# A change to a kernel

A Trainium2 kernel in raw Bass. Each change is traced through the code before it is run; then its result is given, and at the end why.

## The inputs

From the reference program:

~~~python
D_MODEL = 1024
BATCH = 1
SEQ = 512
DEPTH = 1
S5_GROUPS = 16
S5_GROUP_DIM = 16
S5_WIDTH = S5_GROUPS * S5_GROUP_DIM
S5_STATE = 64
S5_DT_MIN = 1e-3
S5_DT_MAX = 1e-1
MLSTM_HEADS = 4
MLSTM_HEAD_DIM = 96
MLSTM_WIDTH = MLSTM_HEADS * MLSTM_HEAD_DIM
MLSTM_CHUNK = 128
CONV_WIDTH = 4
FOX_HEADS = 6
FOX_HEAD_DIM = 64
FOX_WIDTH = FOX_HEADS * FOX_HEAD_DIM
FOX_BLOCK = 128
N_BRANCHES = 3
FFN_HIDDEN = -(-8 * D_MODEL // (3 * 256)) * 256
EPS = 1e-6
IN_SIZES = (S5_WIDTH,
            MLSTM_WIDTH,
            MLSTM_WIDTH,
            MLSTM_WIDTH,
            MLSTM_HEADS,
            MLSTM_HEADS,
            FOX_WIDTH,
            FOX_WIDTH,
            FOX_WIDTH,
            FOX_HEADS,
            N_BRANCHES * D_MODEL)
N_IN = S5_WIDTH + 3 * MLSTM_WIDTH + 2 * MLSTM_HEADS + 3 * FOX_WIDTH + FOX_HEADS + N_BRANCHES * D_MODEL
kernel_name = 'hybrid_s5_mlstm_fox_adaln'
~~~

The reference program's inputs, by name, type and shape:

~~~text
x: float32 [1, 512, 1024]
c: float32 [1, 1024]
mod_w: float32 [1, 1024, 6144]
mod_b: float32 [1, 6144]
norm1_g: float32 [1, 1024]
norm2_g: float32 [1, 1024]
w_in: float32 [1, 1024, 5646]
b_in: float32 [1, 5646]
s5_a_re: float32 [1, 16, 64]
s5_a_im: float32 [1, 16, 64]
s5_log_dt: float32 [1, 16]
s5_b_re: float32 [1, 16, 64, 16]
s5_b_im: float32 [1, 16, 64, 16]
s5_c_re: float32 [1, 16, 16, 64]
s5_c_im: float32 [1, 16, 16, 64]
s5_d: float32 [1, 256]
s5_w_glu: float32 [1, 256, 256]
mlstm_conv_w: float32 [1, 4, 384]
mlstm_conv_b: float32 [1, 384]
mlstm_wq: float32 [1, 4, 96, 96]
mlstm_wk: float32 [1, 4, 96, 96]
mlstm_norm_g: float32 [1, 384]
w_up_s5: float32 [1, 256, 1024]
w_up_mlstm: float32 [1, 384, 1024]
w_up_fox: float32 [1, 384, 1024]
w_out: float32 [1, 1024, 1024]
ffn_w1: float32 [1, 1024, 2816]
ffn_w3: float32 [1, 1024, 2816]
ffn_w2: float32 [1, 2816, 1024]
final_g: float32 [1024]
~~~

## The kernel

This version passes the check below. Parts that the changes do not touch are left out, as marked.

~~~python
import math
from contextlib import ExitStack
import concourse.bass as bass
from concourse import mybir
F32 = mybir.dt.float32
F32R = mybir.dt.float32r
I32 = mybir.dt.int32
ALU = mybir.AluOpType
ACT = mybir.ActivationFunctionType
AX = mybir.AxisListType
P = 128
D = 1024
KB = D // P
L = 512
# ... lines 15 to 20 left out
MH, MD = 4, 96
MW = MH * MD
FH, FD = 6, 64
FW = FH * FD
# ... lines 25 to 33 left out
OFF_MF = OFF_MI + MH
OFF_FQ = OFF_MF + MH
# ... lines 36 to 56 left out
def bcast(ap, n):
    return ap.unsqueeze(2).broadcast_to([ap.shape[0], ap.shape[1], n])
def build(nc, x, c, mod_w, mod_b, norm1_g, norm2_g, w_in, b_in, a_re, a_im, log_dt, b_re, b_im,
# ... lines 60 to 62 left out
    with es:
        base = (nc.sbuf_base + 127) // 128 * 128
        KiB = 1024
        def at(name, shape, dt, kib):
            return nc.alloc_sbuf_tensor_at(name, shape, dt, offset=base + int(kib * KiB))
# ... lines 68 to 77 left out
        ident = sm("ident", [P])
# ... lines 79 to 99 left out
        sel = sm("sel", [10], F32R)
# ... lines 101 to 104 left out
        emt = sm("emt", [NT, MH])
        mden = sm("mden", [2, NT])
        mrms = sm("mrms", [NT * MH])
        nmx = sm("nmx", [2])
# ... lines 109 to 116 left out
        modA = at("modA", [P, 4, 2 * D], F32, 7)
        raw = at("raw", [P, 4, KB, P], F32, 39)
        wlo = at("wlo", [P, 4, KB, P], F32R, 39)
        whi = at("whi", [P, 3, KB, P], F32R, 55)
        gates = at("gates", [P, 24, L], F32, 67)
        whi_3 = at("whi_3", [P, KB, P], F32R, 67)
        tab_c = at("tab_c", [P, NS5, P], F32, 115)
        tab_s = at("tab_s", [P, NS5, P], F32, 71)
        sst = at("sst", [P, 2, NS5, P], F32, 75)
        hkr = at("hkr", [P, NS5, P], F32, 83)
        dall = at("dall", [P, 2, NS5, 5, 32], F32, 87)
        uj = at("uj", [P, 2, 4, P], F32, 97)
        pq = at("pq", [P, 2, L], F32, 97)
        u4 = at("u4", [P, NS5, P], F32, 101)
        rsc = at("rsc", [P, 2, L], F32, 105)
        g4 = at("g4", [P, NS5, P], F32, 107)
        pp = at("pp", [P, 2, L], F32, 111)
        pb = at("pb", [P, 2, L], F32, 111)
        xnT = at("xnT", [P, KB, L], F32, 99)
        hs = at("hs", [P, 2, L], F32, 121)
        xtok = at("xtok", [P, NT, D], F32, 115)
        y5 = at("y5", [P, 2, 4, P], F32, 115)
        cx = at("cx", [P, 3, L], F32, 119)
        khi = at("khi", [P, 3, L], F32R, 119)
        mqk = at("mqk", [P, 3, L], F32, 125)
        hall = at("hall", [P, NT, MW], F32, 125)
        ym_hi = at("ym_hi", [P, 3, L], F32R, 125)
        X = 131
        wqk = at("wqk", [P, 12, MD], F32, X)
        wglu = at("wglu", [P, 2, S5W], F32, X + 11.5)
        pm = at("pm", [P, 1280], F32, X + 6.5)
        vtmp = at("vtmp", [P, 2, L], F32, X + 6.5)
        tmpa = at("tmpa", [P, 2, L], F32, X + 6.5)
        ctmp = at("ctmp", [P, L], F32, X + 11.5)
        tpos = at("tpos", [P, P], F32, X + 11.5)
        bT = at("bT", [P, 2, NS5, P], F32, X + 13.5)
# ... lines 153 to 159 stand in the diff
        msq = at("msq", [P, NT, MW], F32, Z)
        hm = at("hm", [P, 3, L], F32, Z)
        mo = at("mo", [P, 3, L], F32, Z + 6.125)
        vf = at("vf", [P, NT, FW], F32, Z + 12.125)
        qhi = at("qhi", [P, 3, L], F32R, Z + 18.125)
        qf = at("qf", [P, 3, L], F32, Z + 24.125)
        qlo = at("qlo", [P, 3, L], F32R, Z + 24.125)
        kf = at("kf", [P, 3, L], F32, Z + 30.125)
        klo = at("klo", [P, 3, L], F32R, Z + 30.125)
        fz = at("fz", [36, L], F32, Z + 30.125)
        rt = at("rt", [36, L], F32, Z + 32.125)
        lf = at("lf", [10, L], F32, Z + 34.125)
        modB = at("modB", [P, 4, 2 * D], F32, Z)
        fcum = at("fcum", [10, L], F32, Z + 36.125)
        rows1 = at("rows1", [P, P], F32, Z + 36.125)
        rows2 = at("rows2", [P, P], F32, Z + 36.625)
        negm = at("negm", [MH, L], F32, Z + 38.125)
        bsrc = at("bsrc", [P, 2, NS5, GD], F32, Z + 38.125)
        bbar = at("bbar", [P, 2, NS5, GD], F32, Z + 39.125)
        nft = at("nft", [P, 2, L], F32R, Z + 40.125)
        negr = at("negr", [36, L], F32R, Z + 42.125)
        bx = at("bx", [P, 2, NS5, GD], F32, Z + 40.125)
        by = at("by", [P, 2, NS5, GD], F32, Z + 41.125)
        dy = at("dy", [P, 2, NS5, 32], F32, Z + 40.125)
        dx = at("dx", [P, 2, NS5, 32], F32, Z + 44.125)
        cdup = at("cdup", [P, 2, 2, 2, NST], F32, Z + 42.125)
        fo = at("fo", [P, FW], F32, Z + 44.125)
        tmpp = at("tmpp", [P, L], F32, Z + 44.125)
        modrow = at("modrow", [1, 2, 512], F32, Z + 32.125)
        assert Z + 46.125 <= 207.5
        fox = at("fox", [P, 3, L], F32, X + 6)
# ... lines 191 to 205 stand in the diff
        htm2 = at("htm2", [P, 4, L], F32, 131)
        whi4 = at("whi4", [P, 4, KB, P], F32R, 55)
        a_hi = at("a_hi", [P, NF, L], F32R, 71)
        a_lo = at("a_lo", [P, NF, L], F32R, 71 + 44)
        sil = at("sil", [P, 2, L], F32, 159)
        aa = at("aa", [P, 2, L], F32, 163)
        sq2 = at("sq2", [P, 2, L], F32, 159)
        sqa2 = at("sqa2", [P, L], F32, 163)
        gfin = at("gfin", [P, D], F32, 167)
        x1g = at("x1g", [P, KB, L], F32, XT)
        otok = at("otok", [P, NT, D], F32, 71)
        assert 171 <= XT
        ps = [es.enter_context(nc.psum_tensor(f"bank{i}", [P, 512], F32)) for i in range(8)]
        s_const = sem("constants_ready")
        s_zero = sem("zeroed_for_dma")
        s_rows = sem("rows2_loaded")
        s_rows1 = sem("rows1_loaded")
        s_ldt = sem("log_dt_repeated")
        s_x = [sem(f"x_loaded{i}") for i in range(NT)]
        s_mod0 = [sem(f"mod_first_loaded{i}") for i in range(KB)]
        s_small = sem("small_weights_loaded")
        s_s5w = sem("s5_weights_loaded")
        w_loaded = [sem(f"w_loaded{i}") for i in range(4)]
        w_hi = sem("w_hi_ready")
        w_lo = sem("w_lo_ready")
        w_mm = sem("w_chunk_multiplied")
        act_step = sem("act_step")
        dve_step = sem("dve_step")
        pool_step = sem("pool_step")
        s_t3 = sem("s5_exponent_ready")
        s_mag = sem("s5_decay_ready")
        t_rows = sem("rows_transposed")
        t_cols = sem("columns_copied")
        s_cf = sem("silu_c_ready")
        s_modd = sem("mod_first_summed_dve")
# ... lines 241 to 288 left out
        s_rows_m = sem("m_rows_in_parts")
# ... lines 290 to 312 left out
        s_nft = sem("fox_forget_rows")
# ... lines 314 to 316 left out
        s_ft = sem("fox_p_transposed")
# ... lines 318 to 321 left out
        s_foc = sem("fox_out_copied")
        s_yhi = sem("branch_hi")
# ... lines 324 to 362 left out
        row = 0
        for v, n in ((norm1_g, 8), (norm2_g, 8), (mod_b, 48), (b_in[0:OFF_MI], 11), (b_in[OFF_FQ:OFF_FF], 9),
                     (b_in[OFF_G:NIN], 24), (None, 12), (conv_b, 3), (norm_g, 3), (s5_d, 2)):
            ROWS1.append((conv_w.rearrange("t (i n) -> (t i) n", n=P) if v is None else row_view(v, n), n, row))
            row += n
        assert row == P
# ... lines 369 to 379 left out
        PE_COLS = ((1280, 1792), (1792, 2048))
# ... lines 381 to 385 left out
        MQK_AT = [18 + 3 * h for h in range(MH)]
# ... lines 387 to 397 left out
        def _(sp_):
# ... lines 399 to 414 left out
            for q, src in enumerate((c_re, c_im)):
# ... lines 416 to 419 left out
            for c0, n, at0 in ((OFF_MF, MH, 0), (OFF_FF, FH, MH), (OFF_MI, MH, 32)):
# ... lines 421 to 424 left out
            for q, src in enumerate((wq, wk)):
                for e, (h, _, p0, p1, d0) in enumerate(HEAD_PARTS):
                    sp_.dma_start(wqk[p0:p1, 6 * q + e, :], src[h, d0:d0 + p1 - p0, :]).then_inc(s_small, 16)
            for s in range(4, NA):
                sp_.wait_ge(w_mm, s - 3)
                if s == S_F:
                    for c0, n, at0 in ((OFF_MF, MH, 0), (OFF_FF, FH, MH), (OFF_MI, MH, 32)):
# ... lines 432 to 473 left out
            sp_.dma_start(gfin[:], final_g.rearrange("(a n) -> a n", a=1).broadcast_to([P, D])).then_inc(s_gf, 16)
# ... lines 475 to 497 left out
        def _(pool):
            steps = [0]
            nc.gpsimd.memset(ident[:], 0.0).then_inc(s_const, 1)
# ... lines 501 to 503 left out
            nc.gpsimd.affine_select(out=ident[:], in_=ident[:], compare_op=ALU.not_equal, fill=1.0, base=0,
# ... lines 505 to 513 left out
            def link(ins):
                steps[0] += 1
                ins.then_inc(pool_step, 1)
                pool.wait_ge(pool_step, steps[0])
# ... lines 518 to 527 left out
            def decay():
# ... lines 529 to 531 left out
                ts(c_(PK), c_(PK), MAGIC, None, ALU.subtract)
# ... lines 533 to 552 left out
            for h in range(MH):
# ... lines 554 to 567 left out
            for k in H2_POOL:
                pool.wait_ge(s_hf, k + 1)
                T(h_lo[:, k], htm2[:, k % 4], h_hi[:, k].bitcast(F32), ALU.subtract).then_inc(s_hlop, 1)
# ... lines 571 to 579 left out
        def _(act):
            steps = [0]
            def link(ins):
                steps[0] += 1
                ins.then_inc(act_step, 1)
                act.wait_ge(act_step, steps[0])
# ... lines 586 to 589 left out
            act.dma_start(rows2[104:112, :].rearrange("i (j n) -> i j n", n=32),
                          s5_d.rearrange("(i n) -> i n", n=32).unsqueeze(1).broadcast_to([NS5, 4, 32])
# ... lines 592 to 602 left out
            A(rstd[:], ssq[:], ACT.Sqrt, bias=epst[:, 0:1], scale=1.0 / D).then_inc(s_std, 1)
# ... lines 604 to 606 left out
            def tables():
# ... lines 608 to 610 left out
                A(tab_c[:], tab_c[:], ACT.Sin, bias=halfpi[:, 0:1], scale=-TURN).then_inc(s_tab, 1)
# ... lines 612 to 620 left out
            def evac(s):
# ... lines 622 to 624 left out
                if kind == "f":
                    act.wait_ge(s_small, 16 * 15)
                    A(fz[:], src[0:36, :], ACT.Identity, bias=fbias[0:36, 0:1]).then_inc(s_evac, 1)
# ... lines 628 to 630 left out
                if kind == "u":
                    A(uj[:, i], src[:].rearrange("p (c j) -> p j c", j=4), ACT.Identity, bias=b).then_inc(s_evac, 1)
                elif kind in ("mqk", "fk"):
                    dst = {"mqk": mqk, "fk": kf}[kind]
                    A(dst[:, i], src[:], ACT.Identity, bias=b).then_inc(s_evac, 1)
                elif kind in ("mv", "fv"):
# ... lines 637 to 639 left out
                    A(vtmp[:, v % 2], src[:], ACT.Identity, bias=b).then_inc(s_evac, 1)
                elif kind == "mo":
                    act.wait_ge(s_halfb, 4)
                    A(mo[:, i], src[:], ACT.Tanh, bias=hb[:, 24 + i:25 + i], scale=0.5).then_inc(s_evac, 1)
                elif kind == "fq":
                    A(qf[:, i], src[:], ACT.Identity, bias=bq8[:, i:i + 1], scale=FD ** -0.5).then_inc(s_evac, 1)
                    act.wait_ge(s_evac, s + 1)
                    A(qhi[:, i], qf[:, i], ACT.Copy).then_inc(s_qhi, 1)
                else:
                    if i == 0:
                        act.wait_ge(s_ymm, 2)
                    if i == 12:
                        act.wait_ge(s_slabd, 4 * KB)
                    if i == 20:
                        act.wait_ge(s_mcol, 4)
                    if i == 22:
                        act.wait_ge(s_y5, 2)
                    A(gates[:, i], src[:], ACT.Tanh, bias=hb[:, i:i + 1], scale=0.5).then_inc(s_evac, 1)
            def v_copy(v):
                act.wait_ge(s_vt, v + 1)
                src = ps[6][:].rearrange("p (t n) -> p t n", n=P)
                if v >= 3:
                    A(vf[:, :, (v - 3) * P:(v - 2) * P], src, ACT.Copy).then_inc(s_vc, 1)
                    return
                if v == 0:
                    act.wait_ge(s_mod1, 2)
                cuts = sorted({v * P, (v + 1) * P} | {m for m in range(0, MW, MD) if v * P < m < (v + 1) * P})
                for c0, c1 in zip(cuts, cuts[1:]):
                    h, d0 = divmod(c0, MD)
                    ins = A(vm[:, :, h, d0:d0 + c1 - c0], src[:, :, c0 - v * P:c1 - v * P], ACT.Copy)
                ins.then_inc(s_vc, 1)
            def fox_k_hi(i):
                act.wait_ge(s_mqk, MH)
                act.wait_ge(s_evac, A_CHUNKS.index(("fk", i)) + 1)
                A(khi[:, i], kf[:, i], ACT.Copy).then_inc(s_khi, 1)
            def fox_copy(n):
                t, h = divmod(n, FH)
                act.wait_ge(s_ft, n + 1)
                if n >= 2:
                    act.wait_ge(s_fv, n - 1)
                A(pt[:, n % 2, 0:P * (t + 1)], ps[5][:, 0:P * (t + 1)], ACT.Copy).then_inc(s_fc, 1)
# ... lines 681 to 692 stand in the diff
                A(yf_hi[:, :, t * P:(t + 1) * P], fox[:, :, t * P:(t + 1) * P], ACT.Copy).then_inc(s_yhi, 1)
            def row_copy(n):
                act.wait_ge(s_mrow, n + 1)
                ln = PE_COLS[n][1] - PE_COLS[n][0]
                A(modrow[:, n, 0:ln], ps[4 + n][0:1, 0:ln], ACT.Copy).then_inc(s_mrowc, 1)
            for k in range(KB):
                act.wait_ge(s_xt, k + 1)
                A(xnT[:, k], ps[k % 4][:], ACT.Copy).then_inc(s_xnc, 1)
            row_copy(0)
            row_copy(1)
            hi(0)
            hi(1)
            for k in range(KB):
                act.wait_ge(s_modc, 2 + 2 * (k // 4))
                b, g = modc[:, k:k + 1], gs1[:, k:k + 1]
                if k % 2:
                    if k >= 3:
                        act.wait_ge(s_hlo, k - 1)
                    A(hs[:, 1], xnT[:, k], ACT.Identity, bias=b, scale=g).then_inc(s_hs, 1)
                A(h_hi[:, k], xnT[:, k], ACT.Identity, bias=b, scale=g).then_inc(s_hhi, 1)
            hi(2)
            hi(3)
            for t in range(1, S_F1):
                if t >= 4:
                    hi(t)
                if 3 <= t < NA + 3:
                    evac(t - 3)
                if 11 <= t < 17:
                    v_copy(t - 11)
                if t == 7:
                    tables()
                if t == B_AT + 3:
                    act.wait_ge(s_bt, 4)
                    for g in range(4):
                        q, ut = divmod(g, 2)
                        A(bT[:, q, 4 * ut:4 * ut + 4, :].rearrange("p a b -> p (a b)"), ps[BT_BANK[g]][:],
                          ACT.Copy).then_inc(s_btc, 1)
                    blocks = bpad[:].rearrange("n q i j g p -> n (q i) j (g p)")
                    A(blocks[:, :, 0:3], blocks[:, :, 3:4].broadcast_to([P, 16, 3, 32]), ACT.Copy).then_inc(s_brep, 1)
# ... lines 732 to 740 left out
                if t == 16:
                    link(A(lf[:], fz[0:10, :], ACT.Abs))
                    link(A(lf[:], lf[:], ACT.Exp, scale=-1.0))
                    A(lf[:], lf[:], ACT.Ln, bias=1.0).then_inc(s_ln, 1)
                if t == 20:
                    act.wait_ge(s_gt, 1)
                    A(emt[:], gt[:, :, 32:36], ACT.Exp).then_inc(s_emt, 1)
# ... lines 748 to 758 left out
                for h in range(MH):
# ... lines 760 to 768 left out
                    if t == a + 5:
                        for j in range(NT):
                            w = pm[:, PJ[j]:PJ[j] + L - P * j]
                            act.wait_ge(s_md, NT * h + j + 1)
                            A(w, w, ACT.Exp).then_inc(s_me, 1)
# ... lines 774 to 778 left out
                if t == 36:
                    act.wait_ge(s_mvar, 1)
                    A(mrms[:], mrms[:], ACT.Sqrt, bias=epst[:, 0:1], scale=1.0 / MD).then_inc(s_mstd, 1)
                if t == 38:
                    act.wait_ge(s_y5, 2)
                    act.wait_ge(s_ms, NT * MH)
# ... lines 785 to 813 left out
                if 0 <= n < KB:
                    for m in ([n - 1] if n else []) + ([n] if n == KB - 1 else []):
                        act.wait_ge(s_sum, 2 * (m + 1))
                        A(m_hi[:, m], mt[m % 2][:, 0], ACT.Copy, scale=0.5).then_inc(s_mhi, 1)
# ... lines 818 to 841 left out
            A(rstd[:], ps[5][:, 0:NT], ACT.Sqrt, bias=epst[:, 0:1], scale=1.0 / D).then_inc(s_std, 1)
            act.wait_ge(w_loaded[(S_F1 + 2) % 4], SLOT_LOADS[S_F1 + 2])
            A(whi4[:, (S_F1 + 2) % 4], raw[:, (S_F1 + 2) % 4], ACT.Copy).then_inc(w_hi, 1)
            for k in range(KB):
                b = modc[:, 24 + k:25 + k]
                act.wait_ge(s_h2, k + 1)
                if k in H2_POOL:
                    A(htm2[:, k % 4], htmp[:, k % 4], ACT.Identity, bias=b)
                A(h_hi[:, k], htmp[:, k % 4], ACT.Identity, bias=b).then_inc(s_hf, 1)
# ... lines 851 to 896 left out
            A(rstd[:], ps[6][:, 8:8 + NT], ACT.Sqrt, bias=epst[:, 0:1], scale=1.0 / D).then_inc(s_std, 1)
# ... lines 898 to 902 left out
        def _(dve):
            V = nc.vector
            steps = [0]
            def link(ins):
                steps[0] += 1
                ins.then_inc(dve_step, 1)
                dve.wait_ge(dve_step, steps[0])
# ... lines 910 to 925 left out
            def vectors():
# ... lines 927 to 930 left out
                V.tensor_scalar(bq8[:], vec[:, fq0:fq0 + 3], FD ** -0.5, None, ALU.mult).then_inc(s_halfb, 1)
# ... lines 932 to 945 left out
            def exact_exp(o, src):
# ... lines 947 to 949 left out
                ts(c_(KQ), c_(KQ), MAGIC, None, ALU.subtract)
# ... lines 951 to 964 left out
            ts(c_(KQ), c_(KQ), MAGIC, None, ALU.subtract)
# ... lines 966 to 978 left out
            def angles(i):
                r = tab_c[:, i]
                ts(r, tpos[:], sp[:, THP, i:i + 1], MAGIC, ALU.mult, ALU.add)
                ts(r, r, MAGIC, None, ALU.subtract)
                stt(r, tpos[:], f_hi[:, i:i + 1], r, ALU.mult, ALU.subtract)
                stt(r, tpos[:], sp[:, TLO, i:i + 1], r, ALU.mult, ALU.add)
                V.tensor_scalar(r, r, -0.5, 0.5, ALU.max, ALU.min).then_inc(s_ang, 1)
            def coefficients():
# ... lines 987 to 1003 left out
                tt(c_(CI), c_(T1), c_(T2), ALU.subtract)
# ... lines 1005 to 1016 left out
            def b_block(j):
# ... lines 1018 to 1022 left out
                V.tensor_tensor(bpad[:, :, :, j].rearrange("n q i g p -> n (q i) g p"),
                                bbar[:].rearrange("n q i p -> n (q i) p").unsqueeze(2).broadcast_to([P, 16, 2, GD]),
                                bmask[:, 0].rearrange("n (g p) -> n g p", p=GD).unsqueeze(1).broadcast_to([P, 16, 2, GD]),
                                ALU.mult).then_inc(s_bpad, 1)
            def c_masked():
                dve.wait_ge(s_ct, 1)
                dve.wait_ge(s_bpad, 4)
                for q in range(2):
                    V.tensor_tensor(dall[:, q, :, 0, :], ps[5][:, 256 * q:256 * q + 256].rearrange("n (i p) -> n i p", p=32),
                                    bmask[:, q].unsqueeze(1).broadcast_to([P, NS5, 32]), ALU.mult).then_inc(s_ctc, 1)
# ... lines 1033 to 1056 left out
            def lo(s):
                dve.wait_ge(w_hi, s + 1)
                if s == S_F:
                    V.tensor_tensor(wlo[:, s % 4, :, 0:10], raw[:, s % 4, :, 0:10],
                                    w_high(s)[:, :, 0:10].bitcast(F32), ALU.subtract)
                    V.tensor_tensor(wlo[:, s % 4, :, 32:36], raw[:, s % 4, :, 32:36],
                                    w_high(s)[:, :, 32:36].bitcast(F32), ALU.subtract).then_inc(w_lo, 1)
                else:
                    V.tensor_tensor(wlo[:, s % 4], raw[:, s % 4], w_high(s).bitcast(F32),
                                    ALU.subtract).then_inc(w_lo, 1)
# ... lines 1067 to 1081 left out
            for k in range(KB):
# ... lines 1083 to 1094 left out
                V.tensor_tensor(h_lo[:, k], hs[:, k % 2], h_hi[:, k].bitcast(F32), ALU.subtract).then_inc(s_hlo, 1)
            lo(2)
            lo(3)
            def s5_rotate(ut):
# ... lines 1099 to 1110 left out
                V.tensor_tensor(pp[:, 1], pp[:, 1], pq[:, 1], ALU.subtract).then_inc(s_rot, 1)
            def s5_scan(ut):
                dve.wait_ge(s_rot, ut + 1)
                for i in range(4):
                    decay = sp[:, M4, 4 * ut + i:4 * ut + i + 1].broadcast_to([P, P])
# ... lines 1116 to 1118 left out
                ins.then_inc(s_scan, 1)
            def s5_back(ut):
                dve.wait_ge(s_scan, ut + 1)
                co = tab_c[:, 4 * ut:4 * ut + 4].rearrange("p i c -> p (i c)")
                si = tab_s[:, 4 * ut:4 * ut + 4].rearrange("p i c -> p (i c)")
                V.tensor_tensor(pp[:, 0], co, rsc[:, 0], ALU.mult)
                V.tensor_tensor(pq[:, 0], si, rsc[:, 1], ALU.mult)
                V.tensor_tensor(pp[:, 1], si, rsc[:, 0], ALU.mult)
                link(V.tensor_tensor(pq[:, 1], co, rsc[:, 1], ALU.mult))
                for q in range(2):
                    a, b = (w[:, q].rearrange("p (i c) -> p i c", c=P)[:, :, 0:P - 1] for w in (pp, pq))
                    ins = V.tensor_tensor(sst[:, q, 4 * ut:4 * ut + 4, 1:P], a, b, ALU.add if q else ALU.subtract)
                ins.then_inc(s_state, 1)
            def d_diagonal(ut):
                dve.wait_ge(s_kc, ut + 1)
                for i in range(4 * ut, 4 * ut + 4):
                    ins = V.scalar_tensor_tensor(out=hkr[:, i], in0=ident[:], scalar=s5c[:, 104 + i:105 + i],
                                                 in1=hkr[:, i], op0=ALU.mult, op1=ALU.add)
                ins.then_inc(s_hd, 1)
            def forget_rows():
                link(V.memset(rt[:], 0.0))
                dve.wait_ge(s_ln, 1)
                link(V.scalar_tensor_tensor(out=lf[:], in0=fz[0:10, :], scalar=0.0, in1=lf[:],
                                            op0=ALU.min, op1=ALU.subtract))
                link(V.tensor_tensor_scan(fcum[:], ones[0:10, 0:1].broadcast_to([10, L]), lf[:], 0.0,
                                          ALU.mult, ALU.add))
                link(V.tensor_copy(rt[0:MH, :], fz[32:36, :]))
                link(V.tensor_tensor(rt[0:MH, :], rt[0:MH, :], fcum[0:MH, :], ALU.subtract))
                link(V.tensor_tensor_scan(negm[:], rt[0:MH, :], rt[0:MH, :], 0.0, ALU.max, ALU.max))
                link(V.tensor_tensor(rt[32:36, :], negm[:], fcum[0:MH, :], ALU.add))
                link(V.tensor_scalar(rt[32:36, :], rt[32:36, :], -1.0, None, ALU.mult))
                V.tensor_scalar(negm[:], negm[:], -1.0, None, ALU.mult).then_inc(s_rt, 1)
            def m_rows():
                dve.wait_ge(s_rt, 1)
                link(V.tensor_scalar(negr[:], ones[0:36, 0:1].broadcast_to([36, L]), 0.0, None, ALU.mult))
                link(V.tensor_copy(negr[0:MH, :], negm[:]))
# ... lines 1155 to 1161 stand in the diff
                    return vec[:, V_CW + 3 * tap + i:V_CW + 3 * tap + i + 1]
                link(V.tensor_scalar(cx[:, i], mqk[:, i], wc(3), vec[:, V_CB + i:V_CB + i + 1],
                                     ALU.mult, ALU.add))
                for back in range(1, 4):
                    ins = V.scalar_tensor_tensor(out=cx[:, i, back:L], in0=mqk[:, i, 0:L - back],
                                                 scalar=wc(3 - back), in1=cx[:, i, back:L],
                                                 op0=ALU.mult, op1=ALU.add)
                    if back < 3:
                        link(ins)
                    else:
                        ins.then_inc(s_conv, 1)
            m_bank = {0: (3, 0), 1: (4, 0), 3: (4, 384), 2: (7, 0)}
            def m_args(h):
                dve.wait_ge(s_ms, NT * h + 1)
                if h:
                    dve.wait_ge(s_mnum, h)
                for j in range(NT):
                    V.tensor_scalar(pm[:, PJ[j]:PJ[j] + L - P * j], ps[6][:, P * j:L], gt[:, j, h:h + 1], 0.0,
                                    ALU.add, ALU.min).then_inc(s_md, 1)
            def m_weight(h):
                for j in range(NT):
                    dve.wait_ge(s_ms, NT * h + j + 1)
                    dve.wait_ge(s_me, NT * h + j + 1)
                    b, c0 = m_bank[j]
                    w = pm[:, PJ[j]:PJ[j] + L - P * j]
                    V.tensor_tensor(w, w, ps[b][:, c0:c0 + L - P * j], ALU.mult).then_inc(s_mp, 1)
            def m_head(h):
                dve.wait_ge(s_mnum, h + 1)
                if h == 0:
                    dve.wait_ge(s_emt, 1)
                num = ps[5][:, 0:NT * (MD + 1)].rearrange("p (t n) -> p t n", n=MD + 1)
                den = num[:, :, MD]
                link(V.scalar_tensor_tensor(out=mden[:, 0], in0=den, scalar=-1.0, in1=emt[:, :, h],
                                            op0=ALU.mult, op1=ALU.max))
                link(V.tensor_tensor(mden[:, 0], den, mden[:, 0], ALU.max))
                link(V.reciprocal(mden[:, 1], mden[:, 0]))
                V.tensor_tensor(hall[:, :, MD * h:MD * h + MD], num[:, :, 0:MD], bcast(mden[:, 1], MD),
                                ALU.mult).then_inc(s_mh, 1)
            hall16 = hall[:].rearrange("p t (h n) -> p (t h) n", n=MD)
            def m_variance():
                dve.wait_ge(s_mh, MH)
                link(V.tensor_tensor(msq[:], hall[:], hall[:], ALU.mult))
                V.tensor_reduce(mrms[:], msq[:].rearrange("p t (h n) -> p (t h) n", n=MD), AX.X,
                                ALU.add).then_inc(s_mvar, 1)
            def m_norm():
                dve.wait_ge(s_mstd, 1)
                link(V.reciprocal(mrms[:], mrms[:]))
                V.tensor_tensor(hall16, hall16, bcast(mrms[:], MD), ALU.mult).then_inc(s_mn, 1)
            def m_out(i):
                dve.wait_ge(s_mt, i + 1)
                V.scalar_tensor_tensor(out=hm[:, i], in0=mo[:, i], scalar=1.0, in1=ps[(2, 7, 2)[i]][:],
                                       op0=ALU.add, op1=ALU.mult).then_inc(s_hm, 1)
            def nft_row(t):
                if t >= 2:
                    dve.wait_ge(s_fs, FH * (t - 1))
                ln = P * (t + 1)
                if t == 0:
                    dve.wait_ge(s_ms, NT * MH)
                    link(V.tensor_scalar(nft[:], ones[:, 0:2].unsqueeze(2).broadcast_to([P, 2, L]), 0.0, None,
                                         ALU.mult))
# ... lines 1222 to 1230 stand in the diff
            def fox_k_lo(i):
                dve.wait_ge(s_khi, i + 1)
                V.tensor_tensor(klo[:, i], kf[:, i], khi[:, i].bitcast(F32), ALU.subtract).then_inc(s_klo, 1)
            def fox_max(n):
                t, h = divmod(n, FH)
                b = ps[3 + n % 2]
                dve.wait_ge(s_fs, n + 1)
                if n >= 2:
                    dve.wait_ge(s_fe, n - 1)
                link(V.tensor_tensor(b[:, P * t:P * t + P], b[:, P * t:P * t + P], negmask[:], ALU.add))
                V.tensor_reduce(nmx[:, n % 2:n % 2 + 1], b[:, 0:P * (t + 1)], AX.X, ALU.max,
                                negate=True).then_inc(s_fm, 1)
            def fox_out(t):
                dve.wait_ge(s_fe, FH * (t + 1))
                link(V.reciprocal(rinv[:, FH * t:FH * t + FH], rsum[:, FH * t:FH * t + FH]))
                dve.wait_ge(s_fv, FH * (t + 1))
                if t:
                    dve.wait_ge(s_fot, t)
                else:
                    dve.wait_ge(s_nft, NT)
                V.tensor_tensor(fo[:].rearrange("p (h n) -> p h n", n=FD),
                                ps[6][:, 0:FW].rearrange("p (h n) -> p h n", n=FD),
                                bcast(rinv[:, FH * t:FH * t + FH], FD), ALU.mult).then_inc(s_fo, 1)
            def fox_out_copy(t):
                dve.wait_ge(s_fot, t + 1)
                V.tensor_copy(fox[:, :, t * P:(t + 1) * P],
                              ps[5][:, 0:FW].rearrange("p (i n) -> p i n", n=P)).then_inc(s_foc, 1)
            def fox_lo(t):
                dve.wait_ge(s_yhi, 5 + t + 1)
                sl = slice(t * P, (t + 1) * P)
                V.tensor_tensor(yf_lo[:, :, sl], fox[:, :, sl], yf_hi[:, :, sl].bitcast(F32),
                                ALU.subtract).then_inc(s_ylo, 1)
            def merge_lo(n):
                dve.wait_ge(s_mhi, n + 1)
                V.scalar_tensor_tensor(out=m_lo[:, n], in0=mt[n % 2][:, 0], scalar=0.5,
                                       in1=m_hi[:, n].bitcast(F32), op0=ALU.mult,
                                       op1=ALU.subtract).then_inc(s_mlo, 1)
            def gated(n):
# ... lines 1269 to 1272 left out
                m0, banks = mt[n % 2], ((0, 1, 2), (3, 4, 7))[n % 2]
# ... lines 1274 to 1306 left out
            for t in range(1, S_F1):
# ... lines 1308 to 1365 left out
                for h in range(MH):
# ... lines 1367 to 1382 left out
                if t == 38:
                    for i in range(2):
                        dve.wait_ge(s_yhi, i + 1)
                        V.scalar_tensor_tensor(out=ys_lo[:, i].rearrange("p (c j) -> p j c", j=4), in0=y5[:, i],
                                               scalar=0.5,
                                               in1=ys_hi[:, i].bitcast(F32).rearrange("p (c j) -> p j c", j=4),
                                               op0=ALU.mult, op1=ALU.subtract).then_inc(s_ylo, 1)
# ... lines 1390 to 1394 left out
                if t == 42:
                    for i in range(3):
                        dve.wait_ge(s_yhi, 2 + i + 1)
                        V.scalar_tensor_tensor(out=ym_lo[:, i], in0=hm[:, i], scalar=ngh[:, i:i + 1],
                                               in1=ym_hi[:, i].bitcast(F32), op0=ALU.mult,
                                               op1=ALU.subtract).then_inc(s_ylo, 1)
# ... lines 1401 to 1436 left out
            def lo4(s):
                dve.wait_ge(w_hi, s + 1)
                V.tensor_tensor(wlo[:, s % 4], raw[:, s % 4], whi4[:, s % 4].bitcast(F32),
                                ALU.subtract).then_inc(w_lo, 1)
# ... lines 1441 to 1446 left out
            def h2_lo(k):
                dve.wait_ge(s_hf, k + 1)
                V.scalar_tensor_tensor(out=h_lo[:, k], in0=htmp[:, k % 4], scalar=modc[:, 24 + k:25 + k],
                                       in1=h_hi[:, k].bitcast(F32), op0=ALU.add, op1=ALU.subtract
# ... lines 1451 to 1466 left out
            def act_product(n, u, dst):
# ... lines 1468 to 1472 left out
                V.tensor_tensor(dst(a_lo), aa[:, u], dst(a_hi).bitcast(F32), ALU.subtract).then_inc(s_alo, 1)
            with dve.Fori(0, NF // 2 - 1) as i:
                for u in range(2):
                    n = i * 2 + u
                    act_product(n, u, lambda a: a[:, bass.ds(n, 1), :].rearrange("p a b -> p (a b)"))
                    for w in range(2):
                        s = S_F1 + 4 + 2 * u + w
                        dve.wait_ge(w_hi, i * 4 + (s + 1))
                        V.tensor_tensor(wlo[:, s % 4], raw[:, s % 4], whi4[:, s % 4].bitcast(F32),
                                        ALU.subtract).then_inc(w_lo, 1)
            def lo_w2(q):
# ... lines 1484 to 1486 left out
                V.tensor_tensor(wlo[:, s % 4, 0:nk], raw[:, s % 4, 0:nk], whi4[:, s % 4, 0:nk].bitcast(F32),
                                ALU.subtract).then_inc(w_lo, 1)
# ... lines 1489 to 1514 left out
        def _(pe):
            mm = nc.tensor.matmul
            tr = nc.tensor.transpose
            def split_mm(dst, w_h, w_l, m_h, m_l, first, last):
                mm(dst, w_h, m_l, start=first, stop=False)
                mm(dst, w_h, m_h, start=False, stop=False)
                return mm(dst, w_l, m_h, start=False, stop=last)
# ... lines 1522 to 1524 left out
            tr(ps[4][:, 0:P], rows2[:], ident[:]).then_inc(t_rows, 1)
            def turn_vectors():
                pe.wait_ge(s_rows1, 16 * len(ROWS1))
                tr(ps[6][:, 0:P], rows1[:], ident[:]).then_inc(t_rows, 1)
            def mod_rows(k):
# ... lines 1530 to 1532 left out
                for n, (c0, c1) in enumerate(PE_COLS):
                    ins = mm(ps[4 + n][0:1, 0:c1 - c0], cf[:, k:k + 1], (modA, modB)[k // 4][:, k % 4, c0:c1],
# ... lines 1535 to 1537 left out
            def x_transposes(k):
# ... lines 1539 to 1541 left out
                for t in range(NT):
                    ins = tr(ps[k % 4][:, t * P:(t + 1) * P], xtok[:, t, k * P:(k + 1) * P], ident[:])
                ins.then_inc(s_xt, 1)
            def keep_clock(n, bank=6):
                for _ in range(n):
                    mm(ps[bank][:, 0:2 * P], ident[:], ones[:].unsqueeze(1).broadcast_to([P, 2, P]),
                       start=True, stop=True)
            def mod_columns(bank, cols):
                for i in cols:
                    mm(ps[bank][:, i:i + 1], macc1st[:, i * P:(i + 1) * P], ones[:, 0:1], start=True, stop=True)
            def mod_row_columns(bank, n, cols):
                for i in cols:
                    c0 = i * P - PE_COLS[n][0]
                    ins = mm(ps[bank][:, i:i + 1], modrow[:, n, c0:c0 + P], ones[0:1, 0:1], start=True, stop=True)
                return ins
            def b_transposes(g):
                q, ut = divmod(g, 2)
                pe.wait_ge(s_bpad, 4)
                for j in range(4):
                    ins = tr(ps[BT_BANK[g]][:, j * P:(j + 1) * P],
                             bpad[:, q, 4 * ut + j].rearrange("n j g p -> n (j g p)"), ident[:])
# ... lines 1563 to 1584 left out
            def c_transposes():
                pe.wait_ge(s_s5w, 16 * 6)
                for q in range(2):
                    for ut in range(2):
                        c0 = (2 * q + ut) * P
                        ins = tr(ps[5][:, c0:c0 + P], cdup[:, q, ut].rearrange("p a b -> p (a b)"), ident[:])
                ins.then_inc(s_ct, 1)
            def s5_in(ut):
# ... lines 1593 to 1595 left out
                for i in range(4 * ut, 4 * ut + 4):
                    for q in range(2):
                        ins = mm(ps[VIN_BANK[ut][q]][:, (i % 4) * P:(i % 4 + 1) * P], bT[:, q, i, :], u4[:, i],
                                 start=True, stop=True)
                ins.then_inc(s_vin, 1)
            def s5_lags(ut):
# ... lines 1602 to 1605 left out
                for i in range(4 * ut, 4 * ut + 4):
                    for q in range(2):
                        ins = mm(ps[5][:, (i % 4) * P:(i % 4 + 1) * P],
# ... lines 1609 to 1611 left out
            def s5_y(ut):
# ... lines 1613 to 1616 left out
                for i in range(4 * ut, 4 * ut + 4):
                    dst = ps[Y5_BANK[ut]][:, (i % 4) * P:(i % 4 + 1) * P]
                    for q in range(2):
                        mm(dst, dall[:, q, i, 1:5, :].rearrange("n k p -> n (k p)"), sst[:, q, i],
                           start=(q == 0), stop=False)
                    ins = mm(dst, hkr[:, i], u4[:, i], start=False, stop=True)
                ins.then_inc(s_ymm, 1)
            def v_transposes(v):
# ... lines 1625 to 1627 left out
                for t in range(NT):
                    ins = tr(ps[6][:, t * P:(t + 1) * P], vtmp[:, v % 2, t * P:(t + 1) * P], ident[:])
                ins.then_inc(s_vt, 1)
            def m_qk(h):
# ... lines 1632 to 1642 left out
                parts = [(e, part[1]) for e, part in enumerate(HEAD_PARTS) if part[0] == h]
                for q, bank in enumerate((2, 5)):
                    for n, (e, tile) in enumerate(parts):
                        ins = mm(ps[bank][0:MD, :], wqk[:, 6 * q + e, :], cx[:, tile], start=(n == 0),
                                 stop=(n == len(parts) - 1))
                ins.then_inc(s_mqk, 1)
            def m_scores(h):
                if h:
                    pe.wait_ge(s_md, NT * h)
                else:
# ... lines 1653 to 1656 left out
                    pe.wait_ge(s_rows_m, 1)
                mm(ps[6][:], sel[0:36, h:h + 1].broadcast_to([36, P]), negr[:], start=True, stop=True)
# ... lines 1659 to 1661 left out
                for j in range(NT):
                    b, c0 = {0: (3, 0), 1: (4, 0), 3: (4, 384), 2: (7, 0)}[j]
                    mm(ps[b][:, c0:c0 + L - P * j], kr[:, h % 2, j * P:(j + 1) * P], qr[:, h % 2, j * P:L],
                       start=True, stop=True).then_inc(s_ms, 1)
            def m_numerators(h):
                pe.wait_ge(s_mk, NT * (h + 1))
                pe.wait_ge(s_pad, 2)
                if h < MH - 1:
                    pe.wait_ge(s_mqkc, 2 * (h + 2))
                for t in range(NT):
                    for j in range(t + 1):
                        c0 = PJ[j] + P * (t - j)
                        ins = mm(ps[5][:, t * (MD + 1):(t + 1) * (MD + 1)], pm[:, c0:c0 + P], vm[:, j, h, :],
                                 start=(j == 0), stop=(j == t))
                ins.then_inc(s_mnum, 1)
            def glu(n):
                pe.wait_ge(s_wglu, 16)
                pe.wait_ge(s_y5l, 16 * 16)
                if n == 0:
                    pe.wait_ge(s_mqkc, 2 * MH)
                    pe.wait_ge(s_late, 2)
                else:
                    pe.wait_ge(s_mp, NT * MH)
                for k in range(2):
                    ins = mm(ps[(2, 7)[n]][:], wglu[:, k, n * P:(n + 1) * P],
                             y5[:, k].rearrange("p j c -> p (j c)"), start=(k == 0),
                             stop=(k == 1))
                ins.then_inc(s_glu, 1)
            def m_transposes(i):
                pe.wait_ge(s_mn, 1)
                pe.wait_ge(s_glut, 2)
                if i == 2:
                    pe.wait_ge(s_hm, 1)
                for t in range(NT):
                    ins = tr(ps[(2, 7, 2)[i]][:, t * P:(t + 1) * P], hall[:, t, i * P:(i + 1) * P], ident[:])
                ins.then_inc(s_mt, 1)
            def fox_score_pair(pair):
                t, i = divmod(pair, FH // 2)
                ln = P * (t + 1)
                pe.wait_ge(s_nft, t + 1)
                if pair:
                    pe.wait_ge(s_fe, 2 * pair)
                else:
                    pe.wait_ge(s_mp, NT * MH)
                    pe.wait_ge(s_qlo, 3)
                if t == 0:
# ... lines 1708 to 1716 stand in the diff
                        mm(b, q[own, i, tok], k[own, i, 0:ln], start=False, stop=False)
                for b, own in heads:
                    mm(b, qhi[own, i, tok], klo[own, i, 0:ln], start=False, stop=True).then_inc(s_fs, 1)
            def fox_transposes(n, outs):
                t, h = divmod(n, FH)
                pe.wait_ge(s_fe, n + 1)
                if n:
                    pe.wait_ge(s_fc, n)
                else:
                    pe.wait_ge(s_mh, MH)
# ... lines 1727 to 1733 stand in the diff
                pe.wait_ge(s_fc, n + 1)
                if h == 0:
                    pe.wait_ge(*((s_fo, t) if t else (s_late, 3)))
                for j in range(t + 1):
                    ins = mm(ps[6][:, FD * h:FD * h + FD], pt[:, n % 2, j * P:(j + 1) * P],
                             vf[:, j, FD * h:FD * h + FD], start=(j == 0), stop=(j == t))
                ins.then_inc(s_fv, 1)
            def fox_out_transposes(t, copied):
                pe.wait_ge(s_fo, t + 1)
                pe.wait_ge(s_fc, copied)
                if t == 3:
                    pe.wait_ge(s_foc, 3)
                for i in range(3):
                    ins = tr(ps[5][:, i * P:(i + 1) * P], fo[:, i * P:(i + 1) * P], ident[:])
                ins.then_inc(s_fot, 1)
            def mid_jobs(t):
                p = t - FOX_AT
                if 0 <= p - 3 < 12:
                    fox_pv(2 * (p - 3))
                if 0 <= p - 2 < 12:
                    fox_transposes(2 * (p - 2), max(0, (t - 36) // 3))
            def late_mod(g):
                pe.wait_ge(s_slabd, KB * (g + 1))
                pe.wait_ge(*((s_mqkc, 2 * 3), (s_mqkc, 2 * 4), (s_md, NT * MH), (s_hm, 2))[g])
                for i in range(KB):
                    ins = mm(ps[LATE_BANK[g]][:, i:i + 1], macc[g][:, i * P:(i + 1) * P], ones[:, 0:1],
                             start=True, stop=True)
                ins.then_inc(s_mcol, 1)
            def jobs(t):
                if t == C_AT:
                    c_transposes()
                if t == B_AT:
                    pe.wait_ge(s_modc, 3)
                    for g in range(4):
                        b_transposes(g)
                if t == 17:
                    pe.wait_ge(s_rt, 1)
                    pe.wait_ge(s_vc, 6)
                    for i in range(NT):
                        ins = tr(ps[6][:, i * 36:(i + 1) * 36], rt[:, i * P:(i + 1) * P], ident[0:36, 0:36])
# ... lines 1774 to 1783 left out
                for h in range(MH):
# ... lines 1785 to 1833 left out
            def x_again(n):
# ... lines 1835 to 1839 left out
                for t in range(NT):
                    ins = tr(ps[6][:, t * P:(t + 1) * P], xtok2[:, t, n * P:(n + 1) * P], ident[:])
                ins.then_inc(s_x2t, 1)
            for n in range(KB):
# ... lines 1844 to 1855 left out
                for b, (y_h, y_l, nk, need) in enumerate(((ys_hi, ys_lo, 2, 2), (ym_hi, ym_lo, 3, 5),
                                                          (yf_hi, yf_lo, 3, 9))):
# ... lines 1858 to 1866 left out
            def square_columns(src, first):
                for t in range(NT):
                    ins = mm(ps[5][:, t:t + 1], src[:, t * P:(t + 1) * P], ones[:, 0:1],
# ... lines 1870 to 1893 left out
            for t in range(NT):
                ins = mm(ps[3][:, t * P:(t + 1) * P], rstd[:, t:t + 1].broadcast_to([P, P]), ident[:],
# ... lines 1896 to 1943 left out
            for g in range(2 * NT):
# ... lines 1945 to 1947 left out
                if g == NT:
                    pe.wait_ge(s_sqa, 2 * (KB - 2))
                    pe.wait_ge(s_sq, 2 * KB)
                    for t_ in range(NT):
                        cols = slice(t_ * P, (t_ + 1) * P)
                        mm(ps[6][:, 8 + t_:9 + t_], sqa2[:, cols], ones[:, 0:1], start=True, stop=False)
                        ins = mm(ps[6][:, 8 + t_:9 + t_], sq2[:, (KB - 1) % 2, cols], ones[:, 0:1],
# ... lines 1955 to 1959 left out
                for i in range(4):
                    ins = tr(ps[FBANK[g]][:, i * P:(i + 1) * P], xT[:, 4 * half + i, t * P:(t + 1) * P], ident[:])
# ... lines 1962 to 1982 left out
~~~

## The check

Each version is built for the chip and then run in the instruction-level simulator with its race detector on. The run must end, and the outputs must be finite and agree with the reference within bounds. A version can fail by a data race, a semaphore race, a deadlock, NaN or inf, wrong values, a read of memory that it has not written, or a refusal by the build. The simulator fills memory that was never written with NaN and refuses most reads of bytes that still belong to an earlier tile.

## Change 1, to the kernel above

~~~diff
--- before.py
+++ after.py
@@ -153,7 +153,7 @@
         qr = at("qr", [MD, 2, L], F32, X + 13.5)
         kr = at("kr", [MD, 2, L], F32, X + 17.5)
         bpad = at("bpad", [P, 2, NS5, 4, 2, GD], F32, X + 21.5)
-        pf = at("pf", [P, 2, L], F32, X + 21.5)
+        pf = at("pf", [P, 3, L], F32, X)
         pt = at("pt", [P, 2, L], F32, X + 25.5)
         Z = X + 29.5
         vm = at("vm", [P, NT, MH, MD + 1], F32, Z)
@@ -191,15 +191,15 @@
         ym_lo = at("ym_lo", [P, 3, L], F32R, Z)
         ys_hi = at("ys_hi", [P, 2, L], F32R, X + 13.5)
         ys_lo = at("ys_lo", [P, 2, L], F32R, X + 17.5)
-        yf_hi = at("yf_hi", [P, 3, L], F32R, X)
-        yf_lo = at("yf_lo", [P, 3, L], F32R, Z + 6)
+        yf_hi = at("yf_hi", [P, 3, L], F32R, Z + 6)
+        yf_lo = at("yf_lo", [P, 3, L], F32R, X + 6)
         slab = at("slab", [P, 4, D], F32, 91)
         macc = [at("macc0", [P, D], F32, X + 21.5), at("macc1", [P, D], F32, X + 25.5),
                 at("macc2", [P, D], F32, X + 21.5), at("macc3", [P, D], F32, 107)]
         XT = Z + 12.125
         xtok2 = at("xtok2", [P, NT, D], F32, XT)
         xT = at("xT", [P, KB, L], F32, XT + 16)
-        mt = [at("mt0", [P, 3, L], F32, 115), at("mt1", [P, 3, L], F32, X + 6)]
+        mt = [at("mt0", [P, 3, L], F32, 115), at("mt1", [P, 3, L], F32, X)]
         sq = at("sq", [P, 2, L], F32, 115)
         sqa = at("sqa", [P, L], F32, 121)
         htmp = at("htmp", [P, 4, L], F32, 123)
@@ -681,12 +681,12 @@
             def fox_exp(n):
                 t, h = divmod(n, FH)
                 act.wait_ge(s_fm, n + 1)
-                if n >= 2:
-                    act.wait_ge(s_ft, n - 1)
+                if n >= 3:
+                    act.wait_ge(s_ft, n - 2)
                 if n == 0:
                     act.wait_ge(s_mcol, 3)
                 ln = P * (t + 1)
-                A(pf[:, n % 2, 0:ln], ps[3 + n % 2][:, 0:ln], ACT.Exp, bias=nmx[:, n % 2:n % 2 + 1],
+                A(pf[:, n % 3, 0:ln], ps[3 + n % 2][:, 0:ln], ACT.Exp, bias=nmx[:, n % 2:n % 2 + 1],
                   accum_out=rsum[:, n:n + 1]).then_inc(s_fe, 1)
             def fox_hi(t):
                 act.wait_ge(s_foc, t + 1)
@@ -1155,7 +1155,9 @@
                 link(V.tensor_tensor(negr[32:36, :], negm[:], negr[0:MH, :].bitcast(F32), ALU.subtract))
                 link(V.tensor_scalar(sel[:], ones[:, 0:1].broadcast_to([P, 10]), 0.0, None, ALU.mult))
                 link(V.tensor_copy(sel[0:10, :], ident[0:10, 0:10]))
-                V.tensor_copy(sel[32:42, :], ident[32:42, 32:42]).then_inc(s_rows_m, 1)
+                for r in (32, 64):
+                    link(V.tensor_copy(sel[r:r + 10, :], ident[r:r + 10, r:r + 10]))
+                V.tensor_copy(sel[96:106, :], ident[96:106, 96:106]).then_inc(s_rows_m, 1)
             def conv(i):
                 dve.wait_ge(s_evac, A_CHUNKS.index(("mqk", i)) + 1)
                 def wc(tap):
@@ -1222,9 +1224,12 @@
                 else:
                     dve.wait_ge(s_nft, t)
                 v, n_hi = tmpp[0:10, 0:ln], nft[0:10, t % 2, 0:ln]
+                row = nft[:, t % 2, 0:ln]
                 link(V.tensor_scalar(v, fcum[:, 0:ln], fcum[:, P * t:P * t + 1], -1.0, ALU.subtract, ALU.mult))
                 link(V.tensor_copy(n_hi, v))
-                V.tensor_tensor(nft[32:42, t % 2, 0:ln], v, n_hi.bitcast(F32), ALU.subtract).then_inc(s_nft, 1)
+                V.tensor_copy(row[64:74], v)
+                V.tensor_tensor(row[32:42], v, n_hi.bitcast(F32), ALU.subtract)
+                V.tensor_tensor(row[96:106], v, n_hi.bitcast(F32), ALU.subtract).then_inc(s_nft, 1)
             def fox_q_lo(i):
                 dve.wait_ge(s_qhi, i + 1)
                 V.tensor_tensor(qlo[:, i], qf[:, i], qhi[:, i].bitcast(F32), ALU.subtract).then_inc(s_qlo, 1)
@@ -1708,9 +1713,9 @@
                     pe.wait_ge(s_klo, i + 1)
                 tok = slice(t * P, (t + 1) * P)
                 heads = [(ps[3 + e][:, 0:ln], slice(FD * e, FD * e + FD)) for e in range(2)]
-                for e, (b, _) in enumerate(heads):
+                for e, (b, own) in enumerate(heads):
                     h = 2 * i + e
-                    mm(b, sel[:, MH + h:MH + h + 1].broadcast_to([P, P]), nft[:, t % 2, 0:ln],
+                    mm(b, sel[own, MH + h:MH + h + 1].broadcast_to([FD, P]), nft[own, t % 2, 0:ln],
                        start=True, stop=False)
                 for q, k in ((qlo, khi), (qhi, khi)):
                     for b, own in heads:
@@ -1727,7 +1732,7 @@
                 if outs:
                     pe.wait_ge(s_foc, outs)
                 for j in range(t + 1):
-                    ins = tr(ps[5][:, j * P:(j + 1) * P], pf[:, n % 2, j * P:(j + 1) * P], ident[:])
+                    ins = tr(ps[5][:, j * P:(j + 1) * P], pf[:, n % 3, j * P:(j + 1) * P], ident[:])
                 ins.then_inc(s_ft, 1)
             def fox_pv(n):
                 t, h = divmod(n, FH)
~~~

### Trace

**Step 1, the hunks.**
1. `pf` goes from [P,2,L] at X+21.5 to [P,3,L] at X.
2. `yf_hi` goes from X to Z+6, `yf_lo` from Z+6 to X+6, and `mt1` from X+6 to X.
3. `fox_exp` uses three `pf` slots. Its wait becomes `s_ft >= n-2` from n=3. PSUM banks 3/4 and `nmx` stay at n%2.
4. `m_rows` fills `sel` rows 64:74 and 96:106 as well.
5. `nft_row` writes rows 64:74 and 96:106, and `s_nft` moves to the last write.
6. The first matmul of each score pair contracts over `own` (64 rows) instead of 128.
7. `fox_transposes` reads `pf[:, n % 3]`.

**Step 2, addresses.** X=131 and Z=160.5. `pf` covers 131..137, `fox` 137..143, `yf_lo` 137..143, `yf_hi` 166.5..172.5 and `mt1` 131..137. `vf` and `XT` start at 172.625, so `yf_hi` clears both. Nothing reaches beyond the old top, so no space sum is needed.

**Step 3, what is alive under the new `pf`?** `wqk` is [P,12,96] F32, 4.5 KiB, at 131..135.5. Its readers are the matmuls in `m_qk(h)`. Slot 0 (131..133) is first written by `fox_exp(0)`, which waits `s_fm >= 1`. That comes from `fox_max(0)`, which waits `s_fs >= 1`, and the score pair behind it waits `s_mp >= 16`. The product for head 3 needs head 3's scores, which need its q and k from `m_qk(3)`. TensorE matmuls also complete in program order. Every `wqk` read is therefore finished. `hall` and `mqk` end at 131, `tmpa`, `vtmp` and `pm` start at 137.5, and `yf_hi` has left the place. The only remaining overlaps, `mt1` and `htm2`, belong to later phases.

**Step 4, the ring of three.** Trips:
- n=0,1,2 use slots 0,1,2 with no wait.
- n=3 uses slot 0 and waits `s_ft >= 1`, so the transposes of n=0 are done.
- n=12 uses slot 0, last used by n=9, and waits 10. That is exactly after transposes 0..9.
- n=23 uses slot 2, last used by n=20, and waits 21.

Readers use n%3 too. Could the weaker wait expose `nmx` or the score bank? `fox_max(n)` waits `s_fe >= n-1` before rewriting `nmx[n%2]`, and the pair waits `s_fe >= 2*pair` before rewriting banks 3/4. Neither relied on `s_ft`. `rsum` has a column per n. `pt` is guarded by `s_fv` in `fox_copy`, and `macc1` beneath it by `s_mcol >= 3` at n=0, which is kept. A lower wait value adds no cycle.

**Step 5, `yf_lo` on top of `fox`.** `fox_lo(t)` computes `yf_lo[sl] = fox[sl] - yf_hi[sl]`, with output and in0 at identical bytes. Is that overlap harmful? It is an exact element match and not a shift. By the Trainium skill's VectorE page, `tensor_tensor` has no two-port mode, so no half of the tensor runs ahead. ACT's read of `fox[t]` is finished because of `wait_ge(s_yhi, 5 + t + 1)`. `fox_out_copy(t+1)` writes another 128-column slice. No printed line reads `fox[t]` afterwards. The old bytes are not needed.

**Step 6, `yf_hi` at Z+6.** It covers `mo` (166.625..172.625) and the last 64 bytes of `vm` (ending at Z+6.0625). The writer changes from VectorE to ACT and must still come after the `mo` reads in `m_out`. Who orders them? `ym_lo` waits `s_yhi` 3, 4, 5 and `fox_lo` waits 6 and up, so ACT makes `ym_hi` before `yf_hi`. `ym_hi` is derived from `hm`, which `m_out` produces together with its `mo` read. The exact `s_hm` wait before `ym_hi` is in left-out lines, but that data dependence requires it and the change does not touch it. `fox_hi(t)` also waits `s_foc`. The `vm` reads end with `s_mnum`, followed by `s_mh` and the normalisation before `m_out`. `gfin` at 167..171 already lay over `yf_lo`. Its guard is left out; the new tenant's last read is in the same `split_mm` calls, one matmul later than the old one's.

**Step 7, `mt1` at X.** It now lies over `pf`, whose last reader is `fox_transposes(23)`. `fox_out(3)` on DVE waits `s_fv >= 24`, and `fox_pv(23)` waits `s_fc`, which follows `s_ft`. `gated` writes `mt1` on DVE after that in the merge phase. During merges TensorE reads `yf_lo` at 137..143 and `yf_hi` at 166.5, both disjoint from 131..137. With the old layout retained for just one of the three buffers there would be a clash; all three moved together. `htm2` (131..139) is written by ACT after `s_h2`, which follows the second norm over all merged results. Its slot 3 overlaps `yf_lo`, read by merge matmuls earlier in that chain.

**Step 8, `sel`.** The zeroing copy covers all 128 rows and is linked. Rows 0:10, 32:42 and 64:74 are linked, and 96:106 carries `s_rows_m`. The source `ident[r:r+10, r:r+10]` is a 10x10 identity, and the start partitions 64 and 96 are quadrant starts. `m_scores` uses `sel[0:36, h]`, whose rows are unchanged.

**Step 9, `nft`.** At t=0 the whole [P,2,L] is zeroed and linked, so no row is unwritten. `v` is linked, then `n_hi` is linked. The three final instructions only read `v` and `n_hi`, so no read-after-write lies among them. Copying F32 `v` into F32R row 64 gives the same rounding as `n_hi`; rows 32 and 96 hold `v - n_hi`. Both inputs of each subtraction start at partition 0, so the two-quadrant hang does not arise. Do two unmarked writes escape `s_nft`? VectorE is strict FIFO in the PSUM page of the Trainium skill and drains between ops, so the last increment covers the earlier writes. At t=1 the code waits `s_nft >= 1` before overwriting `tmpp`. At t=2 slot 0 waits `s_fs >= 6`, and at t=3 slot 1 waits `s_fs >= 12`: all six heads of the former user are done. `fo` over `tmpp` waits `s_nft >= 4`.

**Step 10, the matmul.** Head e=0 contracts rows 0..63: `sel` has ones at row MH+h and 32+MH+h, giving hi+lo. Head e=1 uses rows 64..127, with ones at 64+MH+h and 96+MH+h. With h=5, MH+h=9, so rows 73 and 105 are inside the filled ranges. Nothing is counted twice. Shapes are [64,128] and [64,ln], both starting at 0 or both at 64. The two row tiles could run at once; do they share a bank? `ps[3 + e]` separates them, and each bank now sees just one row tile in its group. `start=True` covers all 128 output partitions. With bank, operand starts and sum correct, the scores keep their values.

**Step 11, weighing.** No fault was found. The riskiest new access is ACT's write of `yf_hi` over `mo`; the `s_yhi` order closes it. Next is `pf` over `wqk`, closed by `s_fm` through `s_fs` and `s_mp`. Left-out merge and `gfin` waits leave a small doubt. The forecast is a pass.

Verdict before the run: it passes the check (chance of passing: 88 in 100).

### Result

The version passed the check. It also gave the right result on a Trainium2 chip.

## Why change 1 passed

A near version failed with a data race:

~~~text
RaceCondition: Single-core race (core 0)
READ(pf_125) without proper synchronization with prior op WRITE(yf_hi_161) which is Activation instruction #250, but this READ is only synchronized with Activation instructions through #249.
Prior Instruction I-1352 : ACT Activation wait:S[fox_out_copied]>=1 out=[dt.float32r@yf_hi_161_set:[[1536, 128], [512, 3], [1, 128]]] in=[dt.float32@fox_157_set:[[1536, 128], [512, 3], [1, 128]], 0, 1, 0] func=ActivationFunctionType.Copy  update:S[branch_hi]++1
[cut]
~~~

From that version to this one:

~~~diff
--- before.py
+++ after.py
@@ -192,6 +192,6 @@
         ys_hi = at("ys_hi", [P, 2, L], F32R, X + 13.5)
         ys_lo = at("ys_lo", [P, 2, L], F32R, X + 17.5)
-        yf_hi = at("yf_hi", [P, 3, L], F32R, X)
-        yf_lo = at("yf_lo", [P, 3, L], F32R, Z + 6)
+        yf_hi = at("yf_hi", [P, 3, L], F32R, Z + 6)
+        yf_lo = at("yf_lo", [P, 3, L], F32R, X + 6)
         slab = at("slab", [P, 4, D], F32, 91)
         macc = [at("macc0", [P, D], F32, X + 21.5), at("macc1", [P, D], F32, X + 25.5),
@@ -200,5 +200,5 @@
         xtok2 = at("xtok2", [P, NT, D], F32, XT)
         xT = at("xT", [P, KB, L], F32, XT + 16)
-        mt = [at("mt0", [P, 3, L], F32, 115), at("mt1", [P, 3, L], F32, X + 6)]
+        mt = [at("mt0", [P, 3, L], F32, 115), at("mt1", [P, 3, L], F32, X)]
         sq = at("sq", [P, 2, L], F32, 115)
         sqa = at("sqa", [P, L], F32, 121)
~~~

The easiest place to break was the new `pf` at X, three slots over 131..137. It is written and read through all 24 rounds (four blocks of six heads), and `fox_hi(t)` already stores finished blocks before the last round has been read. The near version kept `yf_hi` at X as well, also [P, 3, L], so both names covered the same bytes. The message names the ACT write of `yf_hi`, a Copy from `fox` waiting `fox_out_copied >= 1`, hence `fox_hi(0)`. It writes 128 columns of each slot while the last round still reads `pf`. The READ of `pf` is ordered with Activation only through #249, and the copy is #250. The reader is likely a `tr` in `fox_transposes`; its instruction is cut. Its `s_fe` wait covers its own `A(pf...)`, not the later copy.

Here `at("yf_hi", [P, 3, L], F32R, Z + 6)` puts those writes at 166.5..172.5, away from `pf` and below `vf` at 172.625. `yf_lo` then goes to X+6 over `fox`, element for element and after `wait_ge(s_yhi, 5 + t + 1)`. `mt1` leaves X+6 for X, which is free once the heads are done. In the kernel before the change, `pf` lay at X+21.5, so `yf_hi` at X did not meet it. The rule, that names sharing bytes need ordering between their users, comes from the message and the `at` offsets.

The trace in hindsight. The forecast was right. Steps 2 and 3 decided it: `yf_hi` "has left the place", and `pf` over `wqk` is closed through `s_mp`; step 4's ring waits recount correctly. Step 3 is wrong that `mt1` and `htm2` are the only remaining overlaps: `a_lo`, 44 KiB from 115 to 159, also covers 131..137. It holds the feed-forward products of a still later phase, so the conclusion stands. Step 6 says the new tenant's last read is "one matmul later than the old one's"; in `split_mm`, `m_l` is read by the first matmul and `m_h` last by the third, so two later. Step 9 leans on the drain, which the VectorE page says is no visibility fence. Steps 6 and 7 rested on left-out lines for `ym_hi`, the guard of the `gfin` load, and `gated`. The checker's pass settles those orders for the simulator, and the chip gave the right result. Step 11 ranked `mo` as riskiest, while the near run shows `pf` against `yf_hi`.

To carry over. When a working buffer moves or grows at a fixed offset, list every name over the new range, and check early-block writers of later-phase tensors against a buffer still in use by later blocks.
